# A change to a kernel

A Trainium2 kernel in Tile. Each change is traced through the code before it is run; then its result is given, and at the end why.

## The inputs

From the reference program:

~~~python
D_MODEL = 1024
BATCH = 1
SEQ = 512
DEPTH = 2
HEAD_DIM = 64
HEADS_A = 8
VDIM_A = 2 * HEAD_DIM
WIDTH_A = HEADS_A * VDIM_A
DILATED_GROUPS = ((128, 1), (512, 4), (2048, 16))
N_GROUPS_B = 3
HEADS_PER_GROUP_B = 4
HEADS_B = N_GROUPS_B * HEADS_PER_GROUP_B
WIDTH_B = HEADS_PER_GROUP_B * HEAD_DIM
D_FF = 4 * D_MODEL
ROPE_THETA = 500000.0
ROT_FRACTION = 4
Q_BLOCK = 128
EPS = 1e-6
NEG_INF = -1e30
Q_A_COLS = HEADS_A * 2 * HEAD_DIM
K_A_COLS = HEADS_A * 2 * HEAD_DIM
V_A_COLS = HEADS_A * VDIM_A
QKV_B_COLS = HEADS_B * HEAD_DIM
GATE_COLS = 2 * D_MODEL
IN_COLS = Q_A_COLS + K_A_COLS + V_A_COLS + 3 * QKV_B_COLS + GATE_COLS
IN_SPLITS = (
    Q_A_COLS,
    Q_A_COLS + K_A_COLS,
    Q_A_COLS + K_A_COLS + V_A_COLS,
    Q_A_COLS + K_A_COLS + V_A_COLS + QKV_B_COLS,
    Q_A_COLS + K_A_COLS + V_A_COLS + 2 * QKV_B_COLS,
    Q_A_COLS + K_A_COLS + V_A_COLS + 3 * QKV_B_COLS,
)
kernel_name = "hybrid_diffattn_dilated_encoder"
def setup_inputs(seed: int = 0) -> dict:
    key = jax.random.key(seed)
    ks = jax.random.split(key, 20)
    D = D_MODEL
    nrm = lambda k, shape, s: jax.random.normal(k, shape, jnp.float32) * s
    x = nrm(ks[0], (BATCH, SEQ, D), 1.0)
    c = nrm(ks[1], (BATCH, D), 1.0)
    offsets = jax.random.randint(ks[2], (BATCH, 1), 0, 1024, dtype=jnp.int32)
    positions = (jnp.arange(SEQ, dtype=jnp.int32)[None, :] + offsets).astype(jnp.int32)
    return {
        "x": x,
        "c": c,
        "positions": positions,
        "ada_w": nrm(ks[3], (DEPTH, D, 6 * D), D ** -0.5),
        "ada_b": nrm(ks[4], (DEPTH, 6 * D), 0.02),
        "norm_mix_g": 1.0 + nrm(ks[5], (DEPTH, D), 0.02),
        "norm_mlp_g": 1.0 + nrm(ks[6], (DEPTH, D), 0.02),
        "w_in": nrm(ks[7], (DEPTH, D, IN_COLS), D ** -0.5),
        "qk_gain_a": 1.0 + nrm(ks[8], (DEPTH, 2, HEAD_DIM), 0.02),
        "lambda_a": nrm(ks[9], (DEPTH, 4, HEAD_DIM), 0.1),
        "subln_g_a": 1.0 + nrm(ks[10], (DEPTH, VDIM_A), 0.02),
        "qk_gain_b": 1.0 + nrm(ks[11], (DEPTH, 2, HEAD_DIM), 0.02),
        "w_branch_a": nrm(ks[12], (DEPTH, WIDTH_A, D), WIDTH_A ** -0.5),
        "w_branch_b": nrm(ks[13], (DEPTH, WIDTH_B, D), WIDTH_B ** -0.5),
        "gate_bias": nrm(ks[14], (DEPTH, GATE_COLS), 0.02),
        "w_out": nrm(ks[15], (DEPTH, D, D), D ** -0.5),
        "w_mlp_up": nrm(ks[16], (DEPTH, D, D_FF), D ** -0.5),
        "w_mlp_down": nrm(ks[17], (DEPTH, D_FF, D), D_FF ** -0.5),
    }
def setup_inputs(seed=0):
    import zlib
    import numpy as np
    out = dict(_drawn_inputs(seed))
    spreads = {}
    factors = {'norm_mix_g': 8.0,
     'norm_mlp_g': 2.74,
     'qk_gain_a': 8.0,
     'lambda_a': 8.0,
     'subln_g_a': 8.0,
     'qk_gain_b': 8.0,
     'gate_bias': 8.0}
    for name, (base, spread) in spreads.items():
        noise = np.random.default_rng([zlib.crc32(name.encode()), seed]).standard_normal(out[name].shape)
        drawn = base * np.exp(spread * noise) if base else spread * noise
        out[name] = __import__('jax').numpy.asarray(drawn.astype(out[name].dtype))
    for name, factor in factors.items():
        out[name] = (out[name] * factor).astype(out[name].dtype)
    return out
~~~

## The kernel

This version passes the check below.

~~~python
import math
from contextlib import ExitStack
import numpy as np
import concourse.bass as bass
import concourse.tile as tile
from concourse import mybir
from concourse._compat import with_exitstack
F32 = mybir.dt.float32
R32 = mybir.dt.float32r
BF = mybir.dt.bfloat16
I32 = mybir.dt.int32
AF = mybir.ActivationFunctionType
OP = mybir.AluOpType
AX = mybir.AxisListType
DEPTH = 2
D = 1024
NT = 4
KT = 8
HEADS = 8
NFF = 32
FCH = 4
EPS = 1e-6
NEG = -1e30
ROT = 16
THETA = 500000.0
NB_Q = 14
def _pi_parts():
    two_pi = 2.0 * math.pi
    c1 = round(two_pi * 2.0 ** 8) / 2.0 ** 8
    c2 = round((two_pi - c1) * 2.0 ** 19) / 2.0 ** 19
    c3 = two_pi - c1 - c2
    return c1, c2, c3
@with_exitstack
def trunk(ctx, tc, x, c, pos, ada_w, ada_b, g_mix, g_mlp, w_qkv, w_gate, gain_a, gain_b, lam_a,
          subln, w_ba, w_bb, gate_b, w_out, w_up, w_down, out):
    nc = tc.nc
    pool = lambda name, bufs=1, space=bass.MemoryType.SB: ctx.enter_context(
        tc.tile_pool(name=name, bufs=bufs, space=space))
    PS = bass.MemoryType.PSUM
    consts = pool("consts")
    smallp = pool("small", 24)
    bigp = pool("big", 24)
    rawp = pool("raw", 4)
    wp = pool("w", 5)
    halfp = pool("half", 10)
    pp = pool("p", 2)
    sp = pool("scr", 2)
    accp = pool("acc", 3, PS)
    ssp = pool("ss", 1, PS)
    tpp = pool("tp", 2, PS)
    pvp = pool("pv", 1, PS)
    dram = pool("dram", 1, bass.MemoryType.DRAM)
    def nosync(after, before):
        tc.add_manual_dep(after.ins, before.ins.name,
                          mybir.DependencyInfo(mybir.DependencyClass.NoSync,
                                               mybir.DependencyReason.DATA), reason="order")
    small = lambda shape, name: smallp.tile(shape, F32, name=name, tag="s")
    chain = {"on": False, "last": None}
    def pe(ins):
        if chain["on"] and chain["last"] is not None:
            nosync(ins, chain["last"])
        chain["last"] = ins
        return ins
    matmul = lambda *a, **k: pe(nc.tensor.matmul(*a, **k))
    transpose = lambda *a: pe(nc.tensor.transpose(*a))
    big = lambda shape, dt, name: bigp.tile(shape, dt, name=name, tag="big")
    acc = lambda: accp.tile([128, 512], F32, name="acc", tag="acc")
    tps = lambda: tpp.tile([128, 4, 128], F32, name="tp", tag="tp")
    cbc = consts.tile([128, D], F32, name="cbc")
    nc.sync.dma_start(cbc, bass.AP(tensor=c.tensor, offset=c.offset, ap=[[0, 128], [1, D]]))
    ii = sp.tile([128, 128], F32, name="ii", tag="sq")
    nc.gpsimd.iota(ii, pattern=[[-1, 128]], base=0, channel_multiplier=1,
                   allow_small_or_imprecise_dtypes=True)
    identr = consts.tile([128, 128], R32, name="identr")
    nc.vector.tensor_scalar(identr, ii, 0.0, None, op0=OP.is_equal)
    ident = identr.bitcast(F32)
    half_neg = consts.tile([128, 8], F32, name="half_neg")
    nc.vector.memset(half_neg, -0.5)
    xr = {}
    def load_x(t, src):
        xt = big([128, D], F32, "xt")
        nc.sync.dma_start(xt, src[t])
        return xt
    modT, nscale, nlam, sg, gb = {}, {}, {}, {}, {}
    for l in range(DEPTH):
        modT[l] = consts.tile([128, 48], F32, name=f"modT{l}")
    silu_i = [nc.scalar.activation(cbc, cbc, AF.Silu)]
    adab = {}
    for l in range(DEPTH):
        adab[l] = consts.tile([128, 48], F32, name=f"adab{l}")
        nc.sync.dma_start(adab[l], ada_b[l])
    def ada(l, j):
        raw = rawp.tile([128, D], F32, name="raw", tag="raw")
        nc.sync.dma_start(raw, ada_w[l, j])
        nc.vector.tensor_tensor_reduce(raw, raw, cbc, 1.0, adab[l][:, j:j + 1], OP.mult, OP.add,
                                       modT[l][:, j:j + 1])
    gnorm = {}
    for l in range(DEPTH):
        for m, src in ((0, g_mix), (1, g_mlp)):
            gnorm[l, m] = consts.tile([128, KT], F32, name=f"gn{l}{m}")
            nc.sync.dma_start(gnorm[l, m], src[l])
    post = consts.tile([128, NT], I32, name="post")
    nc.sync.dma_start(post, pos)
    lamt, gaint = {}, {}
    for l in range(DEPTH):
        lamt[l] = sp.tile([128, 4, 64], F32, name="lamt", tag="y")
        nc.sync.dma_start(lamt[l], bass.AP(tensor=lam_a.tensor, offset=lam_a.offset + l * 256,
                                           ap=[[0, 128], [1, 256]]))
        gaint[l] = consts.tile([128, 2, 2, 64], F32, name=f"gain{l}")
        for i, g in enumerate((gain_a, gain_b)):
            nc.sync.dma_start(gaint[l][:, i], bass.AP(tensor=g.tensor, offset=g.offset + l * 128,
                                                      ap=[[0, 128], [1, 128]]))
        sg[l] = consts.tile([128, 1], F32, name=f"sg{l}")
        nc.sync.dma_start(sg[l], subln[l])
        gb[l] = consts.tile([128, 16], F32, name=f"gb{l}")
        nc.sync.dma_start(gb[l], gate_b[l])
    lam_init = {l: 0.8 - 0.6 * math.exp(-0.3 * l) for l in range(DEPTH)}
    for l in range(DEPTH):
        d2 = small([128, 2], "d2")
        lj = sp.tile([128, 2, 64], F32, name="lj", tag="sq")
        lv = lamt[l].rearrange("p (a b) d -> p a b d", b=2)
        nc.vector.tensor_mul(lj, lv[:, :, 0], lv[:, :, 1])
        nc.vector.reduce_sum(d2, lj, axis=AX.X)
        e2 = small([128, 2], "e2")
        silu_i.append(nc.scalar.activation(e2, d2, AF.Exp))
        nlam[l] = consts.tile([128, 1], F32, name=f"nlam{l}")
        nc.vector.tensor_sub(nlam[l], e2[:, 1:2], e2[:, 0:1])
        nc.vector.tensor_scalar(nlam[l], nlam[l], -lam_init[l], None, op0=OP.add)
        nc.vector.tensor_scalar(sg[l], sg[l], 1.0 - lam_init[l], None, op0=OP.mult)
    posf = consts.tile([128, NT], F32, name="posf")
    nc.vector.tensor_copy(posf, post)
    inv_freq = (THETA ** (-np.arange(0, ROT, 2) / ROT)).astype(np.float32)
    ang = consts.tile([128, NT, 8], F32, name="ang")
    for i in range(8):
        nc.vector.tensor_scalar(ang[:, :, i], posf, float(inv_freq[i]), None, op0=OP.mult)
    magic = 1.5 * 2.0 ** 23
    kk = consts.tile([128, NT, 8], F32, name="kk")
    ka = consts.tile([128, NT, 8], F32, name="ka")
    kb = consts.tile([128, NT, 8], F32, name="kb")
    nc.vector.tensor_scalar(kk, ang, 1.0 / (2.0 * math.pi), magic, op0=OP.mult, op1=OP.add)
    nc.vector.tensor_scalar(kk, kk, -magic, None, op0=OP.add)
    nc.vector.tensor_scalar(ka, kk, 1.0 / 2048.0, magic, op0=OP.mult, op1=OP.add)
    nc.vector.tensor_scalar(ka, ka, -magic, 2048.0, op0=OP.add, op1=OP.mult)
    nc.vector.tensor_sub(kb, kk, ka)
    for cp in _pi_parts():
        for kx in (ka, kb):
            nc.vector.scalar_tensor_tensor(ang, kx, -float(cp), ang, op0=OP.mult, op1=OP.add)
    lim = 3.1415925
    nc.vector.tensor_scalar(ang, ang, lim, -lim, op0=OP.min, op1=OP.max)
    sn = consts.tile([128, NT, 8], F32, name="sn")
    cs = consts.tile([128, NT, 8], F32, name="cs")
    silu_i.append(nc.scalar.activation(sn, ang, AF.Sin))
    nc.vector.scalar_tensor_tensor(kk, ang, -1.0, ang, op0=OP.mult, op1=OP.min)
    nc.vector.tensor_scalar(kk, kk, math.pi / 2.0, None, op0=OP.add)
    silu_i.append(nc.scalar.activation(cs, kk, AF.Sin))
    nsn = consts.tile([128, NT, 8], F32, name="nsn")
    nc.vector.tensor_scalar(nsn, sn, -1.0, None, op0=OP.mult)
    GT = consts.tile([128, NT, 4, 64], F32, name="GT")
    ST = consts.tile([128, NT, 2, 4, 16], F32, name="ST")
    def tables(l):
        g = gaint[l]
        nc.gpsimd.tensor_scalar(g[:, :, 0], g[:, :, 0], 0.125, None, op0=OP.mult)
        g4 = g.rearrange("p a b d -> p (a b) d")
        nc.gpsimd.tensor_copy(GT, g4[:, None].to_broadcast([128, NT, 4, 64]))
        for hf in range(2):
            nc.gpsimd.tensor_mul(
                GT[:, :, :, 8 * hf:8 * hf + 8],
                g4[:, None, :, 8 * hf:8 * hf + 8].to_broadcast([128, NT, 4, 8]),
                cs[:, :, None].to_broadcast([128, NT, 4, 8]))
            for ab in range(2):
                for qk in range(2):
                    nc.gpsimd.tensor_mul(
                        ST[:, :, ab, 2 * qk:2 * qk + 2, 8 * hf:8 * hf + 8],
                        g[:, ab, qk, 8 - 8 * hf:16 - 8 * hf][:, None, None].to_broadcast([128, NT, 2, 8]),
                        (nsn, sn)[hf][:, :, None].to_broadcast([128, NT, 2, 8]))
    mask0 = consts.tile([128, 7, 128], BF, name="mask0")
    mask12 = consts.tile([128, 2, 128], BF, name="mask12")
    def masks():
        ii = sp.tile([128, 128], F32, name="ii", tag="sq")
        nc.gpsimd.iota(ii, pattern=[[-1, 128]], base=0, channel_multiplier=1,
                       allow_small_or_imprecise_dtypes=True)
        mf = pp.tile([128, 7, 128], F32, name="mf", tag="p")
        nc.gpsimd.iota(mf, pattern=[[-1, 7], [-4, 128]], base=3, channel_multiplier=4,
                       allow_small_or_imprecise_dtypes=True)
        nc.vector.scalar_tensor_tensor(mf, mf, -1.0, mf, op0=OP.mult, op1=OP.max)
        nc.vector.tensor_scalar(mask0, mf, 64.0, NEG, op0=OP.is_gt, op1=OP.mult)
        nc.vector.scalar_tensor_tensor(mf[:, 0], ii, -1.0, ii, op0=OP.mult, op1=OP.max)
        nc.vector.tensor_scalar(mask12[:, 0], mf[:, 0], 64.0, NEG, op0=OP.is_gt, op1=OP.mult)
        nc.vector.tensor_scalar(mf[:, 1], ii, 0.25, magic, op0=OP.mult, op1=OP.add)
        nc.vector.tensor_scalar(mf[:, 1], mf[:, 1], -magic, -4.0, op0=OP.add, op1=OP.mult)
        nc.vector.tensor_add(mf[:, 1], mf[:, 1], ii)
        nc.vector.tensor_scalar(mf[:, 1], mf[:, 1], 0.0, -1.0, op0=OP.is_equal, op1=OP.add)
        nc.vector.tensor_scalar(mask12[:, 1], mf[:, 1], -NEG, None, op0=OP.mult)
    def split_w(src, n=1024, scale=None):
        raw = rawp.tile([128, 1024], F32, name="raw", tag="raw")
        nc.sync.dma_start(raw[:, :n], src)
        hi = wp.tile([128, 1024], R32, name="wh", tag="wh")
        lo = wp.tile([128, 1024], R32, name="wl", tag="wl")
        if scale is None:
            nc.scalar.activation(hi[:, :n], raw[:, :n], AF.Copy)
            nc.vector.tensor_sub(lo[:, :n], raw[:, :n], hi[:, :n].bitcast(F32))
        else:
            nc.scalar.activation(hi[:, :n], raw[:, :n], AF.Copy, scale=scale)
            nc.vector.scalar_tensor_tensor(lo[:, :n], raw[:, :n], scale, hi[:, :n].bitcast(F32),
                                           op0=OP.mult, op1=OP.subtract)
        return hi, lo
    def mm3(o, sh, sl, mh, ml, start, stop):
        matmul(o, sh, mh, start=start, stop=False)
        matmul(o, sh, ml, start=False, stop=False)
        matmul(o, sl, mh, start=False, stop=stop)
    def rsq(o, a, n):
        nc.gpsimd.tensor_scalar(a, a, EPS, None, op0=OP.add)
        nc.gpsimd.tensor_tensor(o, a, half_neg[:, :n], op=OP.pow)
    def norm(l, m, t, xt, aT, hT):
        n = pp.tile([128, D], F32, name="n", tag="p")
        ms = small([128, 1], "ms")
        rs = small([128, 1], "rs")
        nc.scalar.activation(n, xt, AF.Square, scale=1.0 / 32.0, accum_out=ms)
        rsq(rs, ms, 1)
        nc.scalar.activation(n, xt, AF.Copy, scale=rs)
        bT = modT[l][:, 24 * m:24 * m + 8]
        for q in range(2):
            tp = tps()
            for k in range(4):
                transpose(tp[:, k], n[:, (4 * q + k) * 128:(4 * q + k + 1) * 128], ident)
            h32 = sp.tile([128, 4, 128], F32, name="h32", tag="f512", bufs=6)
            for k in range(4):
                kt = 4 * q + k
                cols = slice(128 * t, 128 * t + 128)
                nc.vector.tensor_scalar(h32[:, k], tp[:, k], aT[:, kt:kt + 1], bT[:, kt:kt + 1],
                                        op0=OP.mult, op1=OP.add)
                nc.scalar.activation(hT[kt][:, 0, cols], h32[:, k], AF.Copy)
                nc.vector.tensor_sub(hT[kt][:, 1, cols], h32[:, k], hT[kt][:, 0, cols].bitcast(F32))
    def affine(l, m):
        aT = small([128, KT], "aT")
        sc = modT[l][:, 24 * m + 8:24 * m + 16]
        nc.vector.scalar_tensor_tensor(aT, sc, 1.0, gnorm[l, m], op0=OP.add, op1=OP.mult)
        return aT
    def grow(l, m):
        g = pp.tile([128, D], F32, name="grow", tag="p")
        for q in range(2):
            tp = tps()
            for k in range(4):
                j = 24 * m + 16 + 4 * q + k
                transpose(tp[:, k], modT[l][:, j:j + 1].to_broadcast([128, 128]), ident)
            nc.scalar.activation(g[:, 512 * q:512 * q + 512], tp.rearrange("p a b -> p (a b)"), AF.Copy)
        return g
    def qkv(l, p, ab, hT):
        w, kv = [], []
        def load(i):
            w.append(split_w(w_qkv[l, p, i], 768))
        def begin():
            kv.extend([big([128, 2, 512], R32, "q2"), big([128, 2, 512], R32, "k2"),
                       halfp.tile([128, 512], R32, name="kl", tag="half"),
                       halfp.tile([128, NT, 128], F32, name="v", tag="half")])
        def slot(t):
            st = {}
            tk = slice(128 * t, 128 * t + 128)
            def part(k0, k1):
                if k0 == 0:
                    if t == 0:
                        begin()
                    st["ps"] = acc()
                for kt in range(k0, k1):
                    wh, wl = w[kt // 2]
                    cw = slice(384 * (kt % 2), 384 * (kt % 2) + 384)
                    mm3(st["ps"][:, :384], hT[kt][:, 0, tk], hT[kt][:, 1, tk], wh[:, cw], wl[:, cw],
                        kt == 0, kt == KT - 1)
                if k1 == KT:
                    st["T"] = after(st["ps"])
            def after(ps):
                v = kv[3]
                ps4 = ps[:, :256].rearrange("p (a d) -> p a d", d=64)
                sq = sp.tile([128, 4, 64], F32, name="sq", tag="sq")
                nc.scalar.activation(sq, ps4, AF.Square, scale=0.125)
                ms = small([128, 4], "ms4")
                rs = small([128, 4], "rs4")
                nc.vector.reduce_sum(ms, sq, axis=AX.X)
                rsq(rs, ms, 4)
                y = sp.tile([128, 4, 64], F32, name="y", tag="y")
                g = GT[:, t, 2 * ab:2 * ab + 2][:, :, None].to_broadcast([128, 2, 2, 64])
                nc.vector.tensor_mul(y.rearrange("p (a b) d -> p a b d", b=2),
                                     ps4.rearrange("p (a b) d -> p a b d", b=2), g)
                sw = sp.tile([128, 4, 2, 8], F32, name="sw")
                nc.vector.tensor_mul(sw, ps4[:, :, :16].rearrange("p a (h d) -> p a h d", h=2)[:, :, ::-1],
                                     ST[:, t, ab].rearrange("p a (h d) -> p a h d", h=2))
                nc.scalar.activation(v[:, t], ps[:, 256:384], AF.Copy)
                nc.gpsimd.tensor_add(y[:, :, :16], y[:, :, :16], sw.rearrange("p a h d -> p a (h d)"))
                nc.vector.tensor_mul(y, y, rs[:, :, None].to_broadcast([128, 4, 64]))
                T = sp.tile([128, 10, 64], R32, name="T", tag="T", bufs=3)
                nc.scalar.activation(T[:, 0:4:3], y[:, 0:2], AF.Copy)
                nc.scalar.activation(T[:, 4:8].rearrange("p (a b) d -> p a b d", b=2),
                                     y[:, 2:4, None].to_broadcast([128, 2, 2, 64]), AF.Copy)
                nc.vector.tensor_sub(T[:, 1:3], y[:, 0:2], T[:, 0:4:3].bitcast(F32))
                nc.vector.tensor_sub(T[:, 8:10], y[:, 2:4], T[:, 4:8:2].bitcast(F32))
                return T.rearrange("p a d -> p (a d)")
            def turn():
                q2, k2, kl, _ = kv
                tp = tps()
                for i in range(4):
                    transpose(tp[:, i].bitcast(R32), st["T"][:, 128 * i:128 * i + 128], identr)
                nc.scalar.activation(q2[:, :, tk], tp[:, 0:2], AF.Copy)
                nc.scalar.activation(k2[:, :, tk], tp[:, 2:4], AF.Copy)
                tp = tps()
                transpose(tp[:, 0].bitcast(R32), st["T"][:, 512:640], identr)
                nc.vector.tensor_copy(kl[:, tk], tp[:, 0])
            return {"parts": [lambda: part(0, 3), lambda: part(3, 6), lambda: part(6, 8)], "turn": turn}
        return {"kv": kv, "load": load, "slots": [slot(t) for t in range(NT)]}
    last_exp = [None]
    def scores(o, c, qt, kv, ks):
        q2, k2, kl, _ = kv
        matmul(o, q2[:, c, qt], k2[:, c, ks], start=True, stop=False)
        r = slice(64 * c, 64 * c + 64)
        matmul(o, q2[r, c, qt], kl[r, ks], start=False, stop=True)
    def to_T(src, dst):
        tp = tps()
        for t in range(NT):
            transpose(tp[:, t], src[:, t], ident)
        tpf = tp.rearrange("p a b -> p (a b)")
        nc.scalar.activation(dst[:, 0], tpf, AF.Copy)
        nc.vector.tensor_sub(dst[:, 1], tpf, dst[:, 0].bitcast(F32))
    def att_a(l, kv, oaT):
        st = {}
        def begin():
            st["pv"] = pvp.tile([128, NT, 128], F32, name="pv", tag="pv")
            st["r0"] = small([128, NT], "r0")
        def tile_(t):
            u = {}
            qt = slice(128 * t, 128 * t + 128)
            def score():
                s = ssp.tile([128, 2, 512], F32, name="s", tag="s")
                for cc in range(2):
                    scores(s[:, cc], cc, qt, kv, slice(0, 512))
                nm = small([128, 2], "nm")
                nc.vector.reduce_max(nm, s, axis=AX.X, negate=True)
                p = u["p"] = pp.tile([128, 2, 512], F32, name="p", tag="p")
                sm = small([128, 2], "sm")
                for cc in range(2):
                    last_exp[0] = nc.scalar.activation(p[:, cc], s[:, cc], AF.Exp, bias=nm[:, cc:cc + 1],
                                                       accum_out=sm[:, cc:cc + 1])
                r2 = small([128, 2], "r2")
                nc.vector.reciprocal(r2, sm)
                rho = small([128, 1], "rho")
                nc.vector.scalar_tensor_tensor(rho, sm[:, 0:1], nlam[l], r2[:, 1:2], op0=OP.mult,
                                               op1=OP.mult)
                if t == 0:
                    begin()
                nc.gpsimd.tensor_copy(st["r0"][:, t:t + 1], r2[:, 0:1])
                nc.vector.scalar_tensor_tensor(p[:, 0], p[:, 1], rho, p[:, 0], op0=OP.mult, op1=OP.add)
            def turn():
                tp = tps()
                for k in range(4):
                    transpose(tp[:, k], u["p"][:, 0, 128 * k:128 * k + 128], ident)
                u["wT"] = sp.tile([128, 4, 128], F32, name="wT", tag="f512", bufs=6)
                nc.scalar.activation(u["wT"], tp, AF.Copy)
            def value():
                for k in range(4):
                    matmul(st["pv"][:, t], u["wT"][:, k], kv[3][:, k], start=k == 0, stop=k == 3)
                if t == NT - 1:
                    after()
            return [score, turn, value] + ([lambda: to_T(st["o"], oaT)] if t == NT - 1 else [])
        def after():
            pv, r0 = st["pv"], st["r0"]
            so = small([128, NT], "so")
            o = st["o"] = sp.tile([128, NT, 128], F32, name="o", tag="f512", bufs=6)
            for t in range(NT):
                nc.scalar.activation(o[:, t], pv[:, t], AF.Square, scale=r0[:, t:t + 1],
                                     accum_out=so[:, t:t + 1])
            nc.gpsimd.tensor_scalar(so, so, 1.0 / 128.0, EPS, op0=OP.mult, op1=OP.add)
            f = small([128, NT], "f")
            nc.gpsimd.tensor_tensor(f, so, half_neg[:, :NT], op=OP.pow)
            nc.gpsimd.tensor_mul(f, f, r0)
            nc.vector.tensor_mul(o, pv, f[:, :, None].to_broadcast([128, NT, 128]))
        return [tile_(t) for t in range(NT)]
    def att_b(kvs, obT):
        st = {}
        def begin():
            st["pv"] = pvp.tile([128, NT, 2, 64], F32, name="pvb", tag="pv")
            st["sum"] = small([128, NT, 2], "sall")
        def tile_(t, hd):
            u = {}
            qt = slice(128 * t, 128 * t + 128)
            hc = slice(64 * hd, 64 * hd + 64)
            def score():
                if t == 0 and hd == 0:
                    begin()
                s = ssp.tile([128, 2, 512], F32, name="s", tag="s")
                scores(s[:, 0], hd, qt, kvs[0], slice(0, 512))
                for g in (1, 2):
                    scores(s[:, 1, 128 * g - 128:128 * g], hd, qt, kvs[g], qt)
                e = u["e"] = pp.tile([128, 6, 128], F32, name="e", tag="p")
                n1 = small([128, 1], "n1")
                n2 = small([128, 1], "n2")
                nc.vector.tensor_tensor_reduce(
                    e[:, 0:4].rearrange("p a b -> p (a b)"), s[:, 0],
                    mask0[:, 3 - t:7 - t].rearrange("p a b -> p (a b)"),
                    -1.0, 1e38, OP.add, OP.min, n1)
                nc.vector.tensor_tensor_reduce(
                    e[:, 4:6].rearrange("p a b -> p (a b)"), s[:, 1, 0:256],
                    mask12.rearrange("p a b -> p (a b)"), -1.0, n1, OP.add, OP.min, n2)
                last_exp[0] = nc.scalar.activation(e, e, AF.Exp, bias=n2, scale=-1.0,
                                                   accum_out=st["sum"][:, t, hd:hd + 1])
            def turn():
                u["wT"] = []
                for a, n in ((0, 4), (4, 2)):
                    tp = tps()
                    for k in range(n):
                        transpose(tp[:, k], u["e"][:, a + k], ident)
                    wt = sp.tile([128, 4, 128], F32, name="wT", tag="f512", bufs=6)
                    nc.scalar.activation(wt[:, :n], tp[:, :n], AF.Copy)
                    u["wT"].append(wt)
            def value():
                pv = st["pv"]
                for k in range(4):
                    matmul(pv[:, t, hd], u["wT"][0][:, k], kvs[0][3][:, k, hc], start=k == 0, stop=False)
                for g in (1, 2):
                    matmul(pv[:, t, hd], u["wT"][1][:, g - 1], kvs[g][3][:, t, hc],
                           start=False, stop=g == 2)
                if t == NT - 1 and hd == 1:
                    after()
            return [score, turn, value] + ([lambda: to_T(st["o"], obT)] if t == NT - 1 and hd == 1 else [])
        def after():
            rb = small([128, NT, 2], "rb")
            nc.vector.reciprocal(rb, st["sum"])
            o = st["o"] = sp.tile([128, NT, 128], F32, name="ob", tag="f512", bufs=6)
            nc.vector.tensor_mul(o.rearrange("p t (a d) -> p t a d", a=2), st["pv"],
                                 rb[:, :, :, None].to_broadcast([128, NT, 2, 64]))
        return [tile_(t, hd) for t in range(NT) for hd in range(2)]
    def proj_T(w, kts, srcT, o=None):
        ps = acc() if o is None else o
        for i, kt in enumerate(kts):
            wh, wl, c0 = w[i]
            cw = slice(c0, c0 + 128)
            mm3(ps, wh[:, cw], wl[:, cw], srcT[kt][:, 0], srcT[kt][:, 1], i == 0, i == len(kts) - 1)
        return ps
    NRAW = 3
    LAG = 2
    AHEAD = 4
    for i in range(16):
        ada(0, (i % 2) * 8 + i // 2)
    tables(0)
    masks()
    for l in range(DEPTH):
        aT = affine(l, 0)
        hT = [big([128, 2, 512], R32, "hT") for _ in range(KT)]
        for t in range(NT):
            if l == 0:
                xr[t] = load_x(t, x)
            norm(l, 0, t, xr[t], aT, hT)
        if l == 0:
            xsrc = x
        else:
            xsrc = x2d
        oaT = [big([128, 2, 512], R32, "oaT") for _ in range(HEADS)]
        obT = [big([128, 2, 512], R32, "obT") for _ in range(2)]
        pieces = [qkv(l, p, int(p < 6), hT) for p in range(NB_Q)]
        gates = {}
        def gate_slot(j, i):
            st = {}
            def part(k0, k1):
                if k0 == 0:
                    if i == 0:
                        gates[j] = [halfp.tile([128, 512], F32, name="gate", tag="half") for _ in range(2)]
                    st["w"] = split_w(w_gate[l, 8 * i + j])
                    st["ps"] = acc()
                wh, wl = st["w"]
                for kt in range(k0, k1):
                    cw = slice(128 * kt, 128 * kt + 128)
                    mm3(st["ps"], wh[:, cw], wl[:, cw], hT[kt][:, 0], hT[kt][:, 1], kt == 0, kt == KT - 1)
                if k1 == KT:
                    src = st["ps"]
                    if j < NRAW:
                        nc.scalar.activation(gates[j][i], src, AF.Copy)
                        src = gates[j][i]
                    st["src"] = src
                    if j >= NRAW:
                        sigmoid()
            def sigmoid():
                ins = nc.scalar.activation(gates[j][i], st["src"], AF.Sigmoid,
                                           bias=gb[l][:, 8 * i + j:8 * i + j + 1])
                nosync(ins, last_exp[0])
            return {"parts": [lambda: part(0, 3), lambda: part(3, 6), lambda: part(6, 8)],
                    "sigmoid": sigmoid}
        slots = []
        for p in range(NB_Q):
            slots += pieces[p]["slots"]
        gslots = [gate_slot(j, i) for j in range(NRAW) for i in range(2)]
        slots += gslots
        due = {}
        tiles = []
        for hf in range(2):
            kvs = [pieces[3 * hf + g]["kv"] for g in range(3)]
            for k, tl in enumerate(att_b(kvs, obT[hf])):
                tiles.append((12 + LAG + 12 * hf + k // 2, k % 2, tl))
        for h in range(HEADS):
            for k, tl in enumerate(att_a(l, pieces[6 + h]["kv"], oaT[h])):
                tiles.append((28 + LAG + 4 * h + k, 0, tl))
        for at, side, tl in tiles:
            for d, stage in enumerate(tl):
                due.setdefault((at + (0, 1, 1, 3)[d], side, ("score", "turn", "value", "out")[d]),
                               []).append(stage)
        chain["on"] = True
        for i in range(4):
            pieces[0]["load"](i)
        def load(k, at):
            p = (k + 3) // 4
            if at == 3:
                p = k // 4
            i = {(1, 0): 0, (3, 1): 1, (3, 2): 2, (0, 3): 3}.get((k % 4, at))
            if i is not None and 0 < p < NB_Q:
                pieces[p]["load"](i)
        for k in range(max(len(slots), max(x[0] for x in due) + 1)):
            run = lambda side, *names: [f() for n in names for f in due.get((k, side, n), [])]
            parts = slots[k]["parts"] if k < len(slots) else [lambda: None] * 3
            load(k, 0)
            load(k, 3)
            parts[0]()
            run(0, "turn", "score")
            load(k, 1)
            parts[1]()
            load(k, 2)
            run(0, "value")
            run(1, "turn", "score")
            if LAG <= k < 4 * NB_Q + LAG:
                slots[k - LAG]["turn"]()
            parts[2]()
            run(1, "value")
            run(0, "out")
            run(1, "out")
        chain["on"] = False
        for g in gslots:
            g["sigmoid"]()
        x1 = {}
        zT = []
        wb = None
        for j in range(KT):
            for jj in range(NRAW if j == 0 else j + AHEAD, min(j + 1 + AHEAD, KT)):
                for i in range(2):
                    for f in gate_slot(jj, i)["parts"]:
                        f()
            if l == 0:
                for i in range(4):
                    ada(0, 16 + 4 * j + i)
            gt = gates[j]
            wh, wl = split_w(w_ba[l, j], scale=sg[l])
            psa = proj_T([(wh, wl, 128 * k) for k in range(KT)], range(KT), oaT)
            if j % 4 == 0:
                wb = split_w(w_bb[l, j // 4])
            psb = proj_T([(wb[0], wb[1], 256 * (j % 4) + 128 * k) for k in range(2)], range(2), obT)
            za = sp.tile([128, 512], F32, name="za", tag="f512", bufs=6)
            zb = sp.tile([128, 512], F32, name="zb", tag="f512", bufs=6)
            nc.vector.tensor_mul(za, psa, gt[0])
            nc.vector.tensor_mul(zb, psb, gt[1])
            nc.gpsimd.tensor_add(za, za, zb)
            z = big([128, 2, 512], R32, "zT")
            nc.scalar.activation(z[:, 0], za, AF.Copy)
            nc.vector.tensor_sub(z[:, 1], za, z[:, 0].bitcast(F32))
            zT.append(z)
        if l + 1 < DEPTH:
            tables(l + 1)
        gm = grow(l, 0)
        for cc in range(2):
            w = [split_w(w_out[l, cc, i]) for i in range(4)]
            cs_ = slice(512 * cc, 512 * cc + 512)
            for t in range(NT):
                if cc == 0:
                    x1[t] = load_x(t, xsrc)
                ps = acc()
                tk = slice(128 * t, 128 * t + 128)
                for kt in range(KT):
                    wh, wl = w[kt // 2]
                    cw = slice(512 * (kt % 2), 512 * (kt % 2) + 512)
                    mm3(ps, zT[kt][:, 0, tk], zT[kt][:, 1, tk], wh[:, cw], wl[:, cw], kt == 0, kt == KT - 1)
                d = sp.tile([128, 512], F32, name="d", tag="f512", bufs=6)
                nc.vector.tensor_mul(d, ps, gm[:, cs_])
                nc.vector.tensor_add(x1[t][:, cs_], x1[t][:, cs_], d)
        aT = affine(l, 1)
        hT = [big([128, 2, 512], R32, "hF") for _ in range(KT)]
        for t in range(NT):
            norm(l, 1, t, x1[t], aT, hT)
        gf = grow(l, 1)
        if l + 1 < DEPTH:
            x2d = dram.tile([NT, 128, D], F32, name=f"x2d{l}")
        for fc in range(NFF // FCH):
            uT = []
            for f in range(FCH):
                j = fc * FCH + f
                wh, wl = split_w(w_up[l, j])
                ps = acc()
                halves = 2 if j < 3 else 1
                for hv in range(halves):
                    wd = 512 // halves
                    hs = slice(hv * wd, hv * wd + wd)
                    for kt in range(KT):
                        kc = slice(128 * kt, 128 * kt + 128)
                        mm3(ps[:, hs], wh[:, kc], wl[:, kc], hT[kt][:, 0, hs], hT[kt][:, 1, hs],
                            kt == 0, kt == KT - 1)
                r = sp.tile([128, 512], F32, name="r", tag="f512", bufs=6)
                q = sp.tile([128, 512], F32, name="q", tag="f512", bufs=6)
                u = big([128, 2, 512], R32, "uT")
                nc.scalar.activation(r, ps, AF.Relu)
                nc.vector.scalar_tensor_tensor(q, ps, 0.0, r, op0=OP.max, op1=OP.mult)
                nc.scalar.activation(u[:, 0], q, AF.Copy)
                nc.vector.tensor_sub(u[:, 1], q, u[:, 0].bitcast(F32))
                uT.append(u)
            for cc in range(2):
                w = [split_w(w_down[l, fc, cc, i]) for i in range(2)]
                cs_ = slice(512 * cc, 512 * cc + 512)
                for t in range(NT):
                    ps = acc()
                    tk = slice(128 * t, 128 * t + 128)
                    for f in range(FCH):
                        wh, wl = w[f // 2]
                        cw = slice(512 * (f % 2), 512 * (f % 2) + 512)
                        mm3(ps, uT[f][:, 0, tk], uT[f][:, 1, tk], wh[:, cw], wl[:, cw], f == 0, f == FCH - 1)
                    d = sp.tile([128, 512], F32, name="d", tag="f512", bufs=6)
                    nc.vector.tensor_mul(d, ps, gf[:, cs_])
                    last = fc == NFF // FCH - 1
                    (nc.vector if last else nc.gpsimd).tensor_add(x1[t][:, cs_], x1[t][:, cs_], d)
                    if last and l == DEPTH - 1:
                        nc.sync.dma_start(out[t, :, cs_], x1[t][:, cs_])
            if l + 1 < DEPTH:
                for i in range(6):
                    ada(l + 1, fc * 6 + i)
        if l + 1 < DEPTH:
            for t in range(NT):
                nc.sync.dma_start(x2d[t], x1[t])
                xr[t] = x1[t]
_ORDER = ["x", "c", "pos", "ada_w", "ada_b", "g_mix", "g_mlp", "w_qkv", "w_gate", "gain_a", "gain_b",
          "lam_a", "subln", "w_ba", "w_bb", "gate_b", "w_out", "w_up", "w_down"]
def _layout(i):
    C = np.ascontiguousarray
    a = {}
    a["x"] = C(np.asarray(i["x"])[0].reshape(128, NT, D).transpose(1, 0, 2))
    a["c"] = C(i["c"])
    a["pos"] = C(np.asarray(i["positions"])[0].reshape(128, NT))
    a["ada_w"] = C(np.asarray(i["ada_w"]).transpose(0, 2, 1)).reshape(DEPTH, 48, 128, D)
    a["ada_b"] = C(np.asarray(i["ada_b"]).reshape(DEPTH, 48, 128).transpose(0, 2, 1))
    a["g_mix"] = C(np.asarray(i["norm_mix_g"]).reshape(DEPTH, KT, 128).transpose(0, 2, 1))
    a["g_mlp"] = C(np.asarray(i["norm_mlp_g"]).reshape(DEPTH, KT, 128).transpose(0, 2, 1))
    w = np.asarray(i["w_in"]).reshape(DEPTH, 4, 2, 128, -1)
    starts = [[o + 256 * g + 128 * hf for o in (3072, 3840, 4608)] for hf in range(2) for g in range(3)]
    starts += [[o + 128 * h for o in (0, 1024, 2048)] for h in range(HEADS)]
    pieces = []
    for st in starts:
        pc = np.concatenate([w[..., s:s + 128] for s in st], axis=-1)
        pieces.append(pc.transpose(0, 1, 3, 2, 4).reshape(DEPTH, 4, 128, 768))
    a["w_qkv"] = C(np.stack(pieces, axis=1))
    def stationary(m):
        dd, k, n = m.shape
        return C(m.reshape(dd, k // 128, 128, n // 128, 128).transpose(0, 3, 2, 1, 4)).reshape(
            dd, n // 128, 128, k)
    def moving(m):
        dd, k, n = m.shape
        return C(m.reshape(dd, k // 256, 2, 128, n // 512, 512).transpose(0, 4, 1, 3, 2, 5)).reshape(
            dd, n // 512, k // 256, 128, 1024)
    a["w_gate"] = stationary(np.asarray(i["w_in"])[:, :, 5376:])
    a["w_ba"] = stationary(np.asarray(i["w_branch_a"]))
    a["w_bb"] = C(stationary(np.asarray(i["w_branch_b"])).reshape(DEPTH, 2, 4, 128, 256)
                  .transpose(0, 1, 3, 2, 4)).reshape(DEPTH, 2, 128, 1024)
    a["w_out"] = moving(np.asarray(i["w_out"]))
    a["w_up"] = stationary(np.asarray(i["w_mlp_up"]))
    wd = moving(np.asarray(i["w_mlp_down"]))
    nf = NFF // FCH
    a["w_down"] = C(wd.reshape(DEPTH, 2, nf, FCH // 2, 128, 1024).transpose(0, 2, 1, 3, 4, 5))
    a["gain_a"] = C(i["qk_gain_a"])
    a["gain_b"] = C(i["qk_gain_b"])
    a["lam_a"] = C(i["lambda_a"])
    a["subln"] = C(np.asarray(i["subln_g_a"]).reshape(DEPTH, 128, 1))
    a["gate_b"] = C(np.asarray(i["gate_bias"]).reshape(DEPTH, 16, 128).transpose(0, 2, 1))
    return a
def kernel(**inputs):
    import concourse.bacc as bacc
    from concourse.bass_utils import run_bass_kernel_spmd
    a = _layout(inputs)
    nc = bacc.Bacc("TRN2", target_bir_lowering=False, num_devices=1, dynamic_dma_scratch_size=1024)
    arrays, args = {}, []
    for name in _ORDER:
        arrays[f"in_{name}"] = a[name]
        args.append(nc.dram_tensor(f"in_{name}", a[name].shape, mybir.dt.from_np(a[name].dtype),
                                   kind="ExternalInput").ap())
    args.append(nc.dram_tensor("out_x", (NT, 128, D), F32, kind="ExternalOutput").ap())
    with tile.TileContext(nc) as tc:
        trunk(tc, *args)
    r = run_bass_kernel_spmd(nc, [arrays], core_ids=[0])
    y = np.asarray(r.results[0]["out_x"])
    return np.ascontiguousarray(y.transpose(1, 0, 2)).reshape(1, 512, D)
~~~

## The check

Each version is built for the chip and then run in the instruction-level simulator with its race detector on. The run must end, and the outputs must be finite and agree with the reference within bounds. A version can fail by a data race, a semaphore race, a deadlock, NaN or inf, wrong values, a read of memory that it has not written, or a refusal by the build. The simulator fills memory that was never written with NaN and refuses most reads of bytes that still belong to an earlier tile. Tile gives a tile its slot at its first write; tiles of one tag take their slots in the order in which the code first writes them, while other ready work may be reordered; a deadlock over slots is found when the kernel is built. The race detector takes semaphore waits and drains, with what follows from them, as order. Queue order serves between TensorE's matmuls and transposes, except in the row-tile case below; on another engine it does not order a compute instruction's write after an earlier compute instruction's read, whatever the distance. It also counts as data races, when nothing orders them, two engines on one PSUM bank and 32-partition quadrant, reads included; two matmuls from different row tiles of one tiling mode into one bank and quadrant; and two Pool instructions in which different Q7 cores both read or both write the same 16 partitions, the cores being counted from each operand's start partition. A wait on an engine's compute instruction covers its earlier compute instructions. Most reads of SBUF or PSUM bytes last written under another tensor's name are refused, padding included.

## Change 1, to the kernel above

~~~diff
--- before.py
+++ after.py
@@ -491,13 +491,13 @@
         for hf in range(2):
             kvs = [pieces[3 * hf + g]["kv"] for g in range(3)]
             for k, tl in enumerate(att_b(kvs, obT[hf])):
-                tiles.append((12 + LAG + 12 * hf + k // 2, k % 2, tl))
+                tiles.append((12 + LAG + 12 * hf + k // 2, k % 2, 1, tl))
         for h in range(HEADS):
             for k, tl in enumerate(att_a(l, pieces[6 + h]["kv"], oaT[h])):
-                tiles.append((28 + LAG + 4 * h + k, 0, tl))
-        for at, side, tl in tiles:
+                tiles.append((28 + LAG + 4 * h + k, 0, 2, tl))
+        for at, side, w, tl in tiles:
             for d, stage in enumerate(tl):
-                due.setdefault((at + (0, 1, 1, 3)[d], side, ("score", "turn", "value", "out")[d]),
+                due.setdefault((at + (0, w, w, w + 2)[d], side, ("score", "turn", "value", "out")[d]),
                                []).append(stage)
         chain["on"] = True
         for i in range(4):
~~~

### Trace

1. Hunk by hunk. There is one hunk, in the schedule builder.
 - att_b tuples gain a field 1, and att_a tuples gain 2.
 - The unpacking loop binds `w`.
 - The stage offsets become `(0, w, w, w + 2)`: att_b keeps (0,1,1,3), att_a moves from (0,1,1,3) to (0,2,2,4).
 - Buffers whose lifetimes move: tag "p" (2 slots), "pv" (1), "s" smalls (24), "half" (10), "f512" (6), "big" (24).

2. The name `w`. Does it overwrite something a closure reads? `qkv` has its own `w, kv = [], []`, `proj_T` takes `w` as a parameter, and gate slots use `st["w"]`. `trunk` itself later assigns `w = [split_w(w_out...` before reading it. No closure takes the loop variable.

3. Loop extent. The last att_a tile is at 28+2+28+3 = 61, so its turn and value come at 63 and its out at 65. The loop runs to `max(len(slots), max(x[0] for x in due) + 1)` = max(62, 66) = 66. No stage is dropped, and `slots[k]` is guarded for k ≥ 62.

4. Tag "p", two slots. Does a third tile become live while two wait for their turns?
 - `run(0, "turn", "score")` runs turn before score.
 - At k=32, turn(30) transposes `u["p"][:, 0, ...]`, then score(32) writes its p. Live before that write: p(30), already read, and p(31). The new tile takes p(30)'s slot.
 - The PE chain puts turn(30) ahead of score(32), and p(32)'s first write is an exp after those scores, so the release does not depend on the new tile. k=45 repeats this with 43, 44, 45.
 - At the end, turn(60) is at 62 and turn(61) at 63, both before `grow` asks for a "p".

5. The att_b to att_a boundary. The last e tiles are both scored at k=29. At k=30 side 0 turns e(29,0), then score(30) takes its slot; afterwards side 1 turns e(29,1). At k=31 there is no turn, and score(31) takes e(29,1)'s slot, whose transposes were issued at k=30. Two slots hold here too.

6. "pv", one slot. `begin()` runs at score t=0, but the slot is taken at the first value matmul. Head 0 writes at 32; pvb's `after()` ran at 30. Head h ends with value and `after()` at 35+4h; head h+1 first writes at 36+4h. The reads of the old tile precede, and Tile waits on them. Within a head the four t groups run one after another, so a `start` does not cut into an open group (PSUM page of the Trainium skill: `first_mm` clears bits, not data).

7. "s" smalls. r0 now lives from 30+4h to 35+4h, so two overlap. Does 24 suffice?
 - Per iteration there are nm, sm, r2, rho, ms4, rs4, most dying at once; with two r0, so, f and a few others the live count is far below 24.
 - If slots were strictly cyclic, the old schedule would already have put rho at k=34 on r0's slot before `after()` read it (2+6+6+6+4 = 24 later tiles). The passing code excludes that, and slots come from a free pool.

8. "half", ten slots. v of head h lives from 24+4h to 35+4h, kl from 26+4h to 33+4h.
 - At k=34 to 35: three v and two kl, five.
 - At k=28 the count is v3–v5, kl3–kl5, v6, kl6, v7 = 9, untouched by the change.
 - At k=61: v13, kl13 and six gates = 8. Gates 3 and 4 come after the loop and need ten in all; value(61) at k=63, the last reader of v13, is earlier in the code and needs no gate.

9. "f512". wT is written by turn and read by value in the same k, as before. o is written at 35+4h and read by `to_T` at 37+4h, two iterations as before; wT(34), wT(35) and o are few against 6. `st["o"]` exists before out, since w+2 > w.

10. "big". oaT[h] is first written at 37+4h instead of 36+4h. q2 and k2 are first written at 26+4h, so the next ones come at 38+4h and first-write order is unchanged. Peak stays at hT 8, oaT up to 8, obT 2, and two pairs q2/k2: 22 of 24. The zT tiles start after the loop.

11. Arithmetic and data. Every stage reads its own `u` or its head's `st`; kv is per piece. No operand, engine or shape changes, and the one-bank "s" scores tile is still emptied by the exps of the preceding score. "tp" is taken and drained in the same pattern.

12. Weighing. The riskiest new access is turn two iterations late on a two-slot "p"; `run(0, "turn", "score")` closes it by reading the oldest tile before the third is written. The other lifetimes have room and keep acyclic order. Forecast: the version passes.

Verdict before the run: it passes the check (chance of passing: 94 in 100).

### Result

The version passed the check.

## Why change 1 passed

A near version deadlocked:

~~~text
DeadlockException: Deadlock detected!
Tile e_1420 (needed by I-1423, InstCustomDveAnt from kernel.py::394) is waiting for a slot of tag 'p' of pool 'p' (bufs=2); all of that tag's slots are held by e_1340, e_1362.
Tile s_1447 (needed by I-1448, InstMatmult from kernel.py::64) is waiting for a slot of tag 's' (without tag= or offset=, a tile's tag is its name) of pool 'ss' (bufs=1); all of that tag's slots are held by s_1413.
Tile wh_1623 (needed by I-1625, InstActivation from kernel.py::200) is waiting for a slot of tag 'wh' (without tag= or offset=, a tile's tag is its name) of pool 'w' (bufs=5); all of that tag's slots are held by wh_1199, wh_1263, wh_1428, wh_1443, wh_1497.
[cut]
~~~

From that version to this one:

~~~diff
--- before.py
+++ after.py
@@ -492,11 +492,11 @@
             kvs = [pieces[3 * hf + g]["kv"] for g in range(3)]
             for k, tl in enumerate(att_b(kvs, obT[hf])):
-                tiles.append((12 + LAG + 12 * hf + k // 2, k % 2, tl))
+                tiles.append((12 + LAG + 12 * hf + k // 2, k % 2, 1, tl))
         for h in range(HEADS):
             for k, tl in enumerate(att_a(l, pieces[6 + h]["kv"], oaT[h])):
-                tiles.append((28 + LAG + 4 * h + k, 0, tl))
-        for at, side, tl in tiles:
+                tiles.append((28 + LAG + 4 * h + k, 0, 2, tl))
+        for at, side, w, tl in tiles:
             for d, stage in enumerate(tl):
-                due.setdefault((at + (0, 2, 2, 4)[d], side, ("score", "turn", "value", "out")[d]),
+                due.setdefault((at + (0, w, w, w + 2)[d], side, ("score", "turn", "value", "out")[d]),
                                []).append(stage)
         chain["on"] = True
~~~

The fragile place is tag "p", whose pool is `pp = pool("p", 2)`. From code and message, the deciding rule is that a third tile of the tag cannot be written until one of two holders has had its last read. Here those reads are the transposes in turn.

att_b scores two tiles per iteration. With `w` = 1, k=15 turns side 0's tile from k=14 before scoring its successor, then does the same for side 1. att_a scores one per iteration. With `w` = 2, k=32 runs turn(30) before score(32), leaving only p(31) held. At the boundary, k=30 turns both e tiles from 29, so p(30) and p(31) fit too.

The near version used `(0, 2, 2, 4)` for att_b as well. At k=15 both e tiles from 14 are unturned, because their turns come at 16, yet the first score at 15 needs a third e. That likely is the message's e_1420, waiting on e_1340 and e_1362. Its reduce cannot empty s_1413, so s_1447's matmul waits, and the `nosync` chain keeps the turns at k=16 behind that matmul: a cycle. The wh wait likely follows from it.

The per-branch field, 1 for att_b and 2 for att_a, prevents this.

On a chip. No chip run of this version is shown, and a pass in the simulator leaves that open.

The trace in hindsight. Steps 4 and 5 decided it: turn before score, and both e tiles turned at k=30. The steady att_b case, where the near version fails, was only noted as unchanged.

Step 10, "Peak stays at hT 8, oaT up to 8, obT 2, and two pairs q2/k2: 22": false. Two pairs last overlap at k=57, up to that iteration's score; oaT[5] is first written by its out, later in the same iteration, so oaT has five, giving 8+5+2+4 = 19.

Step 11, "one-bank": false. `s` is [128, 2, 512] F32, two banks in one slot. "emptied by the exps": false for att_b, where the two `tensor_tensor_reduce` calls read `s` and the exp reads `e`.

Step 7 inferred the free-pool behaviour from the passing code. Its count "2+6+6+6+4 = 24" leaves out `rb`, which att_b's `after()` writes at k=30 after r0; the 24th later tile would be r2 at k=34, not rho, which leaves its conclusion as it was. The run settles only that 24 smalls suffice.

To carry over. When a schedule change delays the stage that last reads a slotted tile, count for each branch how many tiles are scored before that read, including the boundary between branches, and compare with the tag's slots.
